# A change to a kernel

A Trainium2 kernel in Tile. Each change is traced through the code before it is run; then its result is given, and at the end why.

## The inputs

From the reference program:

~~~python
D_MODEL = 1024
BATCH = 1
SEQ = 256
DEPTH = 1
PLE_DIM = 256
DIFF_HEADS = 4
DIFF_HEAD_DIM = 64
DIFF_WIDTH = DIFF_HEADS * 2 * DIFF_HEAD_DIM
MOBA_HEADS = 8
MOBA_HEAD_DIM = 64
MOBA_WIDTH = MOBA_HEADS * MOBA_HEAD_DIM
MOBA_BLOCK = 256
MOBA_TOPK = 3
ROT_DIM = 16
ROPE_THETA = 500000.0
Q_CHUNK = 128
N_BRANCHES = 2
IN_COLS = 4 * DIFF_WIDTH + 4 * MOBA_WIDTH + N_BRANCHES * D_MODEL
EPS = 1e-6
SUBLN_EPS = 1e-5
D_MIX = D_MODEL
HEAD_DIM = 64
NSA_HEADS = 8
NSA_KV_HEADS = 2
NSA_WIDTH = NSA_HEADS * HEAD_DIM
KV_W = NSA_KV_HEADS * HEAD_DIM
CONV_GROUPS = 8
CONV_WIDTH = D_MIX - NSA_WIDTH
CONV_K = 3
CMP_BLK = 32
CMP_STRIDE = 16
SEL_BLK = 64
SEL_TOPN = 8
WINDOW = 512
Q_BLK = 64
FORCE_SCORE = 1e4
REL_BUCKETS = 32
REL_MAX_DIST = 128
PEER_HEADS = 8
PEER_NKEYS = 128
PEER_EXPERTS = PEER_NKEYS * PEER_NKEYS
PEER_QDIM = 128
PEER_TOPK = 16
PEER_CHUNK = 128
IN_COLS_2 = sum(IN_SIZES)
SPLIT_POINTS = tuple(int(v) for v in np.cumsum(IN_SIZES)[:-1])
def setup_inputs(seed=0):
    out = dict(first_inputs(seed))
    for name, value in second_inputs(seed + 1).items():
        if name != "x":
            out[name + "_2"] = value
    return out
def setup_inputs(seed=0):
    import zlib
    import numpy as np
    out = dict(_drawn_inputs(seed))
    spreads = {}
    factors = {'norm_g': 4.678,
     'lambda_k1': 6.171,
     'lambda_q2': 6.301,
     'lambda_k2': 2.765,
     'subln_g': 8.0,
     'ln_ffn_g_2': 4.019,
     'cmp_pe_k_2': 8.0,
     'cmp_pe_v_2': 3.416,
     'norm_attn_g_2': 4.507,
     'norm_conv_g_2': 4.831}
    for name, (base, spread) in spreads.items():
        noise = np.random.default_rng([zlib.crc32(name.encode()), seed]).standard_normal(out[name].shape)
        drawn = base * np.exp(spread * noise) if base else spread * noise
        out[name] = __import__('jax').numpy.asarray(drawn.astype(out[name].dtype))
    for name, factor in factors.items():
        out[name] = (out[name] * factor).astype(out[name].dtype)
    return out
~~~

## The kernel

This version passes the check below. Parts that the changes do not touch are left out, as marked.

~~~python
import math
from contextlib import ExitStack
import numpy as np
import concourse.bass as bass
import concourse.tile as tile
from concourse import mybir
from concourse._compat import with_exitstack
F32 = mybir.dt.float32
F32R = mybir.dt.float32r
U32 = mybir.dt.uint32
AF = mybir.ActivationFunctionType
OP = mybir.AluOpType
AX = mybir.AxisListType
PSUM = bass.MemoryType.PSUM
DRAM = bass.MemoryType.DRAM
P = 128
S = 256
D = 1024
NT = 2
KD = 8
BIG = 1e30
LAM0 = 0.8 - 0.6 * math.exp(-0.3 * 0)
C_ID = 0
C_MASK = C_ID + 128
C_COS = C_MASK + 256
C_SIN = C_COS + 32
C_IOTA = C_SIN + 32
C_I16 = C_IOTA + 128
C_TOK = C_I16 + 16
C_BLK = C_TOK + 1
C_ROW = C_BLK + 8
C_END = C_ROW + 1
def _bucket(dist):
    n = np.maximum(dist, 0)
    r = np.log(np.maximum(n, 1).astype(np.float32) / np.float32(16)) / np.float32(math.log(8.0))
    large = 16 + (r * np.float32(16)).astype(np.int32)
    return np.where(n < 16, n, np.minimum(large, 31))
# ... lines 38 to 63 left out
G_NORM, G_MIX, G_FFN = 0, 8, 16
G_NA, G_NC = 24, 28
G_CONV = 32
G_BM = 44
G_SUB = G_BM + 48
G_PE = G_SUB + 1
G_END = G_PE + 32
R_FG, R_LNF, R_C, R_LAM = 0, 1024, 2048, 3072
R_END = 3072 + 256
SLOT = [0, 4, 1, 5, 2, 6, 3, 7]
def _chunk(w):
    k = w.shape[0] // P
    return w.reshape(k, P, w.shape[1]).transpose(1, 0, 2)
def _prep(a):
# ... lines 78 to 126 left out
    o["keys"] = kb.reshape(P, 8, 2 * P)
    o["u"] = a["peer_u_2"][0].reshape(P, P, KD, P).transpose(1, 3, 2, 0)
    o["v"] = a["peer_v_2"][0].reshape(P, P, D).transpose(1, 0, 2)
    o["cst"], o["oh"] = _consts()
    return {k: np.ascontiguousarray(v, np.float32) for k, v in o.items()}
class Even:
    def __init__(self, pool):
        self.pool = pool
    def tile(self, shape, dtype, **kw):
        n = int(np.prod(shape[1:]))
        if n % 16 == 0:
            return self.pool.tile(shape, dtype, **kw)
        t = self.pool.tile([shape[0], -(-n // 16) * 16], dtype, **kw)[:, :n]
        if len(shape) == 2:
            return t
        names = "abc"[:len(shape) - 1]
        return t.rearrange(f"p ({' '.join(names)}) -> p {' '.join(names)}", **dict(zip(names, shape[1:])))
@with_exitstack
def tile_block(ctx, tc, d, out, NK=40, CONV="0.2 0.2 1.1 1.1 1.2", K1=4, M0=7, MR=65, ML=8, MQ=40, WB=3, NTAIL=3, WARM=7):
    nc = tc.nc
    V, A, G, T = nc.vector, nc.scalar, nc.gpsimd, nc.tensor
    uid = [0]
    def nm(s):
        uid[0] += 1
        return f"{s}_{uid[0]}"
    const = Even(ctx.enter_context(tc.tile_pool(name="const", bufs=1)))
    wp = Even(ctx.enter_context(tc.tile_pool(name="wp", bufs=3)))
    dram = ctx.enter_context(tc.tile_pool(name="dram", bufs=1, space=DRAM))
    psum = ctx.enter_context(tc.tile_pool(name="psum", bufs=1, space=PSUM))
    def gp():
        return psum.tile([P, 512], F32, name=nm("pg"), tag="pg", bufs=3)
    def sp():
        return psum.tile([P, 512], F32, name=nm("sc"), tag="sc", bufs=3)
    po_n = [0]
    def op_():
        po_n[0] += 1
        return psum.tile([P, 512], F32, name=nm("po"), tag=f"po{po_n[0] % 2}", bufs=1)
    def oa_():
        return psum.tile([P, 512], F32, name=nm("po"), tag="po0", bufs=1)
    ga_n = [0]
    def ga_():
        ga_n[0] += 1
        if ga_n[0] % 4 == 0:
            return psum.tile([P, 512], F32, name=nm("pg"), tag="po1", bufs=1)
        return gp()
    outer = ExitStack()
    xp = Even(outer.enter_context(tc.tile_pool(name="xp", bufs=1)))
    small = outer.enter_context(tc.tile_pool(name="small", bufs=3))
    x = xp.tile([P, NT, D], F32, name="x")
    cst = const.tile([P, C_END], F32, name="cst")
    cols = const.tile([P, G_END], F32, name="cols")
# ... lines 178 to 180 left out
    nc.scalar.dma_start(cols, d["cols"])
    ident = cst[:, C_ID:C_ID + P]
    maskD = cst[:, C_MASK:C_MASK + 2 * P]
    ones = const.tile([P, 1], F32, name="ones")
    V.memset(ones, 1.0)
    edge = ctx.enter_context(tc.tile_pool(name="edge", bufs=1, side="right"))
    mhalf = edge.tile([P, 24], F32, name="mhalf")
    V.memset(mhalf, -0.5)
    modc = const.tile([P, 48], F32, name="modc")
    hThi = const.tile([P, KD, S], F32R, name="hThi")
    hTlo = const.tile([P, KD, S], F32R, name="hTlo")
    gt_d = dram.tile([2, D], F32, name="gt_d")
    g1_d = dram.tile([P, P, P], F32, name="g1_d")
    g_flat = g1_d.rearrange("i j (t o) -> (i j t) o", o=1)
    cB = xp.tile([P, D], F32, name="cB")
    gt1B = xp.tile([P, D], F32, name="gt1B")
    bias = xp.tile([P, 8, S], F32, name="bias")
    r1 = xp.tile([P, 32], F32, name="r1")
    z_ = bias[:, 0, :]
    V.memset(z_, 0.0)
    for _ in range(WARM):
        T.matmul(op_()[:, 0:S], z_[:, 0:P], z_, start=True, stop=True)
    def keep_warm(n, bank):
        t = bank()
        for _ in range(n):
            tc.keep_in_program_order(T.matmul(t[:, 0:S], ident, maskD, start=True, stop=True))
    def rsq(out_ap, ss, n, eps, pool=None):
        w = ss.shape[-1]
        t = (pool or small).tile([P, 8], F32, name=nm("rv"), tag="rv")
        G.tensor_scalar(t[:, :w], ss, 1.0 / n, eps, op0=OP.mult, op1=OP.add)
        G.tensor_tensor(out_ap, t[:, :w], mhalf[:, :w], op=OP.pow)
    def split(src, hi, lo, lo_eng=None):
        A.activation(hi, src, AF.Copy)
        (lo_eng or V).tensor_tensor(lo, src, hi.bitcast(F32), op=OP.subtract)
    mod_rate = [M0, 0, MR]
    wt_n, mod_pool, mod_left = [0], [], [ML]
    def wtile(src, n=1024, lo_eng=None, parts=1):
        f = wp.tile([P, 1024], F32, name=nm("wf"), tag="wf", bufs=4)
        nc.sync.dma_start(f[:, :n], src)
        h = wp.tile([P, 1024], F32R, name=nm("wh"), tag="wh", bufs=3)
        l = wp.tile([P, 1024], F32R, name=nm("wl"), tag="wl", bufs=3)
        for i in range(parts):
            c_ = slice(i * n // parts, (i + 1) * n // parts)
            split(f[:, c_], h[:, c_], l[:, c_], lo_eng)
        wt_n[0] += 1
        if mod_pool and len(mod_order) > mod_left[0] and (wt_n[0] - mod_rate[0]) * mod_rate[2] >= 100 * (49 - mod_rate[1] - len(mod_order)):
            mod_step(mod_pool[0])
        return h, l
    def mm3(dst, lh, ll, k, tt, h, l, first, last):
        t = slice(tt * P, tt * P + P)
        c = 0
        for p in dst if isinstance(dst, list) else [dst]:
            w = h.shape[-1] // len(dst) if isinstance(dst, list) else h.shape[-1]
            p, hh, l_ = p[:, :w], h[:, c:c + w], l[:, c:c + w]
            T.matmul(p, lh[:, k, t], hh, start=first, stop=False)
            T.matmul(p, lh[:, k, t], l_, start=False, stop=False)
            T.matmul(p, ll[:, k, t], hh, start=False, stop=last)
            c += w
    def gemm_nat(pst, src, lh, ll, nk=KD, n=512, last=True, w0=None):
        for kp in range(nk // 2):
            h, l = w0 if w0 and kp == 0 else wtile(src[:, 2 * kp:2 * kp + 2, :].rearrange("p a b -> p (a b)"), 2 * n)
            for kk in range(2):
                k = 2 * kp + kk
                o = slice(n * kk, n * kk + n)
                for tt in range(NT):
                    mm3(pst[tt], lh, ll, k, tt, h[:, o], l[:, o], k == 0, last and k == nk - 1)
    def pieces(n, g):
        for tt in range(NT):
            ps = g[tt] if isinstance(g[tt], list) else [g[tt]]
            w = 512 // len(ps)
            for i, p in enumerate(ps):
                c = 512 * n + w * i
                yield tt, n + i, n == 1 and i == len(ps) - 1, p[:, :w], slice(c, c + w)
    def gemm_tail(pst, src, lh, ll, k0, nk, first, last):
        ws = [wtile(src[:, 2 * kp:2 * kp + 2, :].rearrange("p a b -> p (a b)")) for kp in range(2)]
        for tt in range(NT):
            for i, p in enumerate(pst[tt] if isinstance(pst[tt], list) else [pst[tt]]):
                w = 512 // (len(pst[tt]) if isinstance(pst[tt], list) else 1)
                for kk in range(4):
                    h, l = ws[kk // 2]
                    o = slice(512 * (kk % 2) + w * i, 512 * (kk % 2) + w * i + w)
                    mm3(p, lh, ll, k0 + kk, tt, h[:, o], l[:, o], first and kk == 0, last and kk == 3)
    def gemm_T(pst, src, lo_eng=None, parts=1):
        for kp in range(KD // 2):
            h, l = wtile(src[:, 2 * kp:2 * kp + 2, :].rearrange("p a b -> p (a b)"), lo_eng=lo_eng, parts=parts)
            for kk in range(2):
                k = 2 * kp + kk
                for b in range(4):
                    o = slice(512 * kk + 128 * b, 512 * kk + 128 * b + 128)
                    dst = pst[b // 2][:, (b % 2) * S:(b % 2) * S + S]
                    T.matmul(dst, h[:, o], hThi[:, k, :], start=(k == 0 and b % 2 == 0), stop=False,
                             skip_group_check=True)
                    T.matmul(dst, h[:, o], hTlo[:, k, :], start=False, stop=False, skip_group_check=True)
                    T.matmul(dst, l[:, o], hThi[:, k, :], start=False, stop=(k == KD - 1 and b % 2 == 1),
                             skip_group_check=True)
    def transpose_rows(tp, src, nk, emit, step=3, between=None):
        for g0 in range(0, nk // 2, step):
            ks = range(g0, min(g0 + step, nk // 2))
            ts = {k2: tp() for k2 in ks}
            for tt in range(NT):
                for k2 in ks:
                    for kk in range(2):
                        k = 2 * k2 + kk
                        T.transpose(ts[k2][:, kk * S + tt * P:kk * S + tt * P + P], src(tt)[:, k * P:k * P + P], ident)
                if between and g0 == 0:
                    between(tt)
            for k2 in ks:
                for kk in range(2):
                    emit(2 * k2 + kk, ts[k2][:, kk * S:kk * S + S])
    def emit_scaled(hi, lo, sc_of):
        def f(k, p):
            s = sc_of(k)
            A.activation(hi[:, k, :], p, AF.Copy, scale=s)
            V.scalar_tensor_tensor(lo[:, k, :], p, s, hi[:, k, :].bitcast(F32), op0=OP.mult, op1=OP.subtract)
        return f
    def emit_affine(pool, ca, cb):
        def f(k, p):
            t = pool.tile([P, S], F32, name=nm("hf"), tag="hf", bufs=2)
            A.activation(t, p, AF.Identity, scale=modc[:, ca + k:ca + k + 1], bias=modc[:, cb + k:cb + k + 1])
            V.tensor_copy(hThi[:, k, :], t)
            V.tensor_tensor(hTlo[:, k, :], t, hThi[:, k, :].bitcast(F32), op=OP.subtract)
        return f
    def norm_T(pool, src, tt, ca, cb, tag="hf"):
        t_ = slice(tt * P, tt * P + P)
        for g0 in range(0, KD, 4):
            ts = sp()
            hf = pool.tile([P, 4, P], F32, name=nm("hf"), tag=tag, bufs=2)
            for kk in range(4):
                k = g0 + kk
                T.transpose(ts[:, kk * P:kk * P + P], src[:, k * P:k * P + P], ident)
            for kk in range(4):
                k = g0 + kk
                A.activation(hf[:, kk, :], ts[:, kk * P:kk * P + P], AF.Identity, scale=modc[:, ca + k:ca + k + 1],
                             bias=modc[:, cb + k:cb + k + 1])
            V.tensor_copy(hThi[:, g0:g0 + 4, t_], hf)
            V.tensor_tensor(hTlo[:, g0:g0 + 4, t_], hf, hThi[:, g0:g0 + 4, t_].bitcast(F32), op=OP.subtract)
    mod_order = [*range(8, 16), *range(0, 8), *range(16, 24), *range(32, 40), *range(24, 32), *range(40, 48)]
    def mod_step(wk):
        j = mod_order.pop(0)
        w = wk.tile([P, D], F32, name=nm("wm"), tag="wm", bufs=WB)
        tc.keep_in_program_order(nc.sync.dma_start(w, d["w_mod"][j]))
        tc.keep_in_program_order(
            V.scalar_tensor_tensor(w, w, 0.5, cB, op0=OP.mult, op1=OP.mult, accum_out=modc[:, j:j + 1]))
        if j % 8 == 7:
            mod_done(j - 7)
    def mod_done(lo):
        m = modc[:, lo:lo + 8]
        V.tensor_tensor(m, m, cols[:, G_BM + lo:G_BM + lo + 8], op=OP.add)
        if lo in (8, 32):
            gcol = G_MIX if lo == 8 else G_FFN
            V.scalar_tensor_tensor(m, m, 1.0, cols[:, gcol:gcol + 8], op0=OP.add, op1=OP.mult)
        if lo in (16, 40):
            nc.gpsimd.dma_start(gt_d[int(lo == 40)].rearrange("(k p) -> p k", p=P), m)
            if lo == 16:
                nc.gpsimd.dma_start(gt1B, gt_d[0:1, :].broadcast_to([P, D]))
    with ExitStack() as sa:
        pa = Even(sa.enter_context(tc.tile_pool(name="pa", bufs=1)))
        wk = Even(sa.enter_context(tc.tile_pool(name="wk", bufs=2)))
        w0 = wtile(d["w_in"][0][:, 0:2, :].rearrange("p a b -> p (a b)"), parts=2)
        first = iter([sp, sp, sp, oa_])
        transpose_rows(lambda: next(first)(), lambda tt: x[:, tt, :], KD,
                       emit_scaled(hThi, hTlo, lambda k: cols[:, G_NORM + k:G_NORM + k + 1]), 4)
        st = pa.tile([P, 8], F32, name="st")
        sq = wk.tile([P, D], F32, name="sq", tag="sq", bufs=1)
        r = pa.tile([P, NT], F32, name="r")
        rq = pa.tile([P, NT], F32, name="rq")
        rh = pa.tile([P, NT], F32, name="rh")
        def norm_x():
            nc.sync.dma_start(cst[:, P:C_END], d["cst"][:, P:C_END])
            for tt in range(NT):
                A.activation(sq, x[:, tt, :], AF.Square, accum_out=st[:, tt:tt + 1])
            rsq(r, st[:, 0:2], D, 1e-6)
            V.tensor_scalar(rq, r, -0.125, None, op0=OP.mult)
            V.tensor_scalar(rh, r, 0.5, None, op0=OP.mult)
        fg = pa.tile([P, D], F32, name="fg")
        lam = pa.tile([P, 4], F32, name="lam")
        nlam = pa.tile([P, 1], F32, name="nlam")
        def late_loads():
            rows = wk.tile([P, 256], F32, name="rows", tag="nat", bufs=2)
            tc.keep_in_program_order(nc.sync.dma_start(rows, d["rows"][0:1, R_LAM:R_LAM + 256].broadcast_to([P, 256])))
            tc.keep_in_program_order(nc.sync.dma_start(cB, d["rows"][0:1, R_C:R_C + D].broadcast_to([P, D])))
            lt = wk.tile([P, 128], F32, name="lt", tag="jk")
            V.scalar_tensor_tensor(lt[:, 0:64], rows[:, 0:64], 1.0, rows[:, 64:128], op0=OP.mult, op1=OP.mult,
# ... lines 364 to 370 left out
            V.scalar_tensor_tensor(cB, sq, 1.0, cB, op0=OP.add, op1=OP.mult)
            mod_pool.append(wk)
        def proj(ci, consume):
            g = [ga_() for _ in range(NT)]
            gemm_nat(g, d["w_in"][ci], hThi, hTlo, w0=None if ci else w0)
            if ci == 0:
                norm_x()
            for tt in range(NT):
                consume(tt, g[tt])
        cs = cst[:, C_COS:C_COS + 32].rearrange("p (t e) -> p t e", t=NT)
        sn = cst[:, C_SIN:C_SIN + 32].rearrange("p (t e) -> p t e", t=NT)
        def rope(nat, tt):
            v = nat[:, tt, :].rearrange("p (h e) -> p h e", e=64)
            t1 = wk.tile([P, 8, 16], F32, name=nm("t1"), tag="t1")
            t2 = wk.tile([P, 8, 16], F32, name=nm("t2"), tag="t2")
            b = lambda a: a[:, tt, None, :].to_broadcast([P, 8, a.shape[-1]])
            V.tensor_tensor(t1, v[:, :, 0:16], b(cs), op=OP.mult)
            V.tensor_tensor(t2[:, :, 0:8], v[:, :, 8:16], b(sn[:, :, 0:8]), op=OP.mult)
            V.tensor_tensor(t2[:, :, 8:16], v[:, :, 0:8], b(sn[:, :, 8:16]), op=OP.mult)
            V.tensor_tensor(v[:, :, 0:16], t1, t2, op=OP.add)
        def qk(ci, scl, emit):
            nat = wk.tile([P, NT, 512], F32, name=nm("nat"), tag="nat", bufs=2)
            def c(tt, g):
                A.activation(nat[:, tt, :], g, AF.Copy, scale=scl[:, tt:tt + 1])
                rope(nat, tt)
            proj(ci, c)
            transpose_rows(sp, lambda tt: nat[:, tt, :], 4, emit)
        def qk_pair(ci, name):
            t = pa.tile([P, 3, 4, S], F32, name=name, tag="big", bufs=2)
            G.memset(t[64:128, 0], 0.0)
            G.memset(t[0:64, 1], 0.0)
            def eq(k, p):
                A.activation(t[0:64, 0, k, :], p[0:64, :], AF.Copy)
                V.tensor_copy(t[64:128, 1, k, :], p[64:128, :])
            def ek(k, p):
                A.activation(t[:, 2, k, :], p, AF.Copy)
            qk(ci, rq, eq)
            qk(ci + 1, r, ek)
            return t
        def scores(t, j, tt, sums, j0):
            nk = (tt + 1) * P
            s = sp()
            pm = wk.tile([P, 2, S], F32, name=nm("pm"), tag="pm", bufs=3)
            mn = small.tile([P, 2], F32, name=nm("mn"), tag="mn")
# ... lines 415 to 425 left out
        def transp_p(srcs, tt):
            t = sp()
            n = len(srcs) * (tt + 1)
            for i in range(n):
                s_, kk = srcs[i // (tt + 1)], i % (tt + 1)
                T.transpose(t[:, i * P:i * P + P], s_[:, kk * P:kk * P + P], ident)
            w = wk.tile([P, 4, P], F32, name=nm("wT"), tag="wT", bufs=2)
            A.activation(w[:, :n, :], t[:, :n * P].rearrange("p (a b) -> p a b", b=P), AF.Copy)
            return w
        def rel_bias():
            oh = pa.tile([33, 384], F32, name="oh")
            nc.gpsimd.dma_start(oh, d["oh"])
            rel = pa.tile([33, 8], F32, name="rel")
            nc.gpsimd.dma_start(rel, d["rel"])
            e8 = dram.tile([8, 384], F32, name="e8")
            er = dram.tile([P, 8, 384], F32, name="er")
            t = op_()
            T.matmul(t[0:8, :384], rel, oh, start=True, stop=True)
            e_ = pa.tile([8, 384], F32, name="e_")
# ... lines 445 to 451 left out
        dv = pa.tile([P, NT, 512], F32, name="dv")
        proj(2, lambda tt, g: A.activation(dv[:, tt, :], g, AF.Copy, scale=r[:, tt:tt + 1]))
        oan = pa.tile([P, NT, 512], F32, name="oan")
        ca = pa.tile([P, NT, 4], F32, name="ca")
        for tt in range(NT):
            sums = small.tile([P, 8], F32, name=nm("sums"), tag="sums")
            po = oa_()
            nk = (tt + 1) * P
            for h in range(4):
                pm = scores(dqk, h, tt, sums, 2 * h)
                rs = small.tile([P, 2], F32, name=nm("rs"), tag="rs")
# ... lines 463 to 471 left out
            ss = small.tile([P, 4], F32, name=nm("ss"), tag="ss")
            for h in range(4):
                jk = wk.tile([P, P], F32, name=nm("jk"), tag="jk")
# ... lines 475 to 479 left out
        mv = pa.tile([P, NT, 4, 2, P], F32, name="mv")
        G.memset(mv, 0.0)
        def mv_c(tt, g):
            gv = g.rearrange("p (j m e) -> p j m e", j=4, m=2)
            for m in range(2):
                A.activation(mv[:, tt, :, m, 64 * m:64 * m + 64], gv[:, :, m, :], AF.Copy, scale=r[:, tt:tt + 1])
        proj(5, mv_c)
        rel_bias()
        obn = pa.tile([P, NT, 512], F32, name="obn")
        for tt in range(NT):
            sums = small.tile([P, 8], F32, name=nm("sums"), tag="sums")
# ... lines 491 to 498 left out
            rs = small.tile([P, 8], F32, name=nm("rs8"), tag="rs8")
# ... lines 500 to 504 left out
        def silu_gate(tt, g, dst):
            th = wk.tile([P, 512], F32, name=nm("th"), tag="th")
            A.activation(th, g, AF.Tanh, scale=rh[:, tt:tt + 1])
            V.scalar_tensor_tensor(th, th, 1.0, g, op0=OP.add, op1=OP.mult)
            G.tensor_tensor(dst[:, tt, :], dst[:, tt, :], th, op=OP.mult)
        def diff_gate(tt, g):
            silu_gate(tt, g, oan)
            V.tensor_tensor(oan[:, tt, :].rearrange("p (h e) -> p h e", e=P),
                            oan[:, tt, :].rearrange("p (h e) -> p h e", e=P),
                            ca[:, tt, :, None].to_broadcast([P, 4, P]), op=OP.mult)
        proj(6, diff_gate)
        proj(7, lambda tt, g: silu_gate(tt, g, obn))
        obhi = pa.tile([P, 8, S], F32R, name="obhi")
        oblo = pa.tile([P, 8, S], F32R, name="oblo")
        subc = pa.tile([P, 1], F32, name="subc")
        V.tensor_scalar(subc, cols[:, G_SUB:G_SUB + 1], 0.5 * (1.0 - LAM0), None, op0=OP.mult)
        half = pa.tile([P, 1], F32, name="half")
        V.memset(half, 0.5)
        tc.keep_in_program_order(nc.sync.dma_start(fg, d["rows"][0:1, R_FG:R_FG + D].broadcast_to([P, D])))
        pT = pa.tile([P, 2, S], F32, name="pT")
        nc.gpsimd.dma_start(pT, d["pT"])
        pThi = pa.tile([P, 2, S], F32R, name="pThi")
        pTlo = pa.tile([P, 2, S], F32R, name="pTlo")
        split(pT, pThi, pTlo)
        ple = pa.tile([P, NT, D], F32, name="ple")
        def ple_half(n):
            g = [ga_() for _ in range(NT)]
            gemm_nat(g, d["w_ple"][n], pThi, pTlo, nk=2)
            for tt in range(NT):
                A.activation(ple[:, tt, n * 512:n * 512 + 512], g[tt], AF.Copy)
        sg = [pa.tile([P, NT, D], F32, name=f"sg{a_}", tag="big", bufs=2) for a_ in range(2)]
# ... lines 536 to 567 left out
        s1 = pa.tile([P, NT, 3], F32, name="s1")
        s2 = pa.tile([P, NT, 3], F32, name="s2")
        y = sg[0]
        r12 = pa.tile([P, NT], F32, name="r12")
        sv = pa.tile([P, NT, 3, 2], F32, name="sv")
        for n in range(2):
# ... lines 574 to 583 left out
            for tt, i, last, p, c_ in pieces(n, g):
                xs = x[:, tt, c_]
                w = xs.shape[-1]
                th = wk.tile([P, 512], F32, name=nm("th"), tag="th")[:, :w]
# ... lines 588 to 596 left out
                if last:
                    v3 = small.tile([P, 1], F32, name=nm("v3"), tag="v3")
# ... lines 599 to 609 left out
        for tt in range(NT):
# ... lines 611 to 613 left out
    def zero_gates(zero, n):
        return nc.gpsimd.dma_start(g1_d.rearrange("i j t -> i (j t)")[:, 1024 * n:1024 * n + 1024].rearrange("i (a b) -> i a b", b=512),
                                   zero[:, None, :].to_broadcast([P, 2, 512]))
    with ExitStack() as sb:
        pb = Even(sb.enter_context(tc.tile_pool(name="pb", bufs=1)))
        wk = Even(sb.enter_context(tc.tile_pool(name="wkb", bufs=2)))
        cw1 = pb.tile([P, 2, 16, 64], F32, name="cw1")
        cw2 = pb.tile([P, 256], F32, name="cw2")
        zero = pb.tile([P, 512], F32, name="zero")
        G.memset(zero, 0.0)
        def proj_T(ci, consume):
            g = [gp(), gp()]
            gemm_T(g, d["w_in2"][ci])
            for b in range(4):
                consume(b, g[b // 2][:, (b % 2) * S:(b % 2) * S + S])
        vp = pb.tile([P, NT, 2, 2, P], F32, name="vp")
        G.memset(vp, 0.0)
        gate = pb.tile([P, NT, 24], F32, name="gate")
# ... lines 632 to 635 left out
        for tt in range(NT):
# ... lines 637 to 643 left out
        for tt in range(NT):
# ... lines 645 to 649 left out
        kvT = pb.tile([P, 4, S], F32, name="kvT")
# ... lines 651 to 656 left out
        qT = pb.tile([P, 4, S], F32, name="qT")
        proj_T(1, lambda b, p: A.activation(qT[:, b, :], p, AF.Copy, scale=-0.125))
        qp = pb.tile([P, 2, 4, S], F32, name="qp")
# ... lines 660 to 663 left out
        blk = pb.tile([P, 2, 16, 32], F32, name="blk")
        for i in range(2):
            V.tensor_copy(blk[:, i, :, 30], cols[:, G_PE + 16 * i:G_PE + 16 * i + 16])
            for b in range(2):
                src = kvT[64 * b:64 * b + 64, i, :].rearrange("p (n jj jp) -> p jp jj n", jj=8, jp=2)
                for jp in range(2):
                    for hf in range(2):
# ... lines 671 to 673 left out
                        else:
                            A.activation(dst, src[:, jp, :, hf:hf + 15], AF.Copy)
        t = sp()
        for i in range(2):
            for j in range(16):
                T.matmul(t[0:31, 64 * i:64 * i + 64], blk[:, i, j, 0:31], cw1[:, i, j, :], start=(j == 0), stop=(j == 15))
        pcs = pb.tile([32, P], F32, name="pcs")
        V.tensor_copy(pcs[0:31, :], t[0:31, 0:P])
        t = sp()
        T.transpose(t[:, 0:31], pcs[0:31, :], ident[0:31, 0:31])
        ga = pb.tile([P, 32], F32, name="ga")
        gb = pb.tile([P, 30], F32, name="gb")
# ... lines 686 to 693 left out
        gl = pb.tile([P, 30], F32, name="gl")
        V.tensor_scalar(gl, gb, 0.5, None, op0=OP.mult)
        t = sp()
        for b in range(2):
            T.matmul(t[:, 16 * b:16 * b + 15], cw2[0:64, P * b:P * b + P], gl[0:64, 15 * b:15 * b + 15],
                     start=True, stop=True)
        kcb = pb.tile([P, 2, 16], F32, name="kcb")
        V.memset(kcb, 0.0)
        V.tensor_copy(kcb[:, :, 0:15], t[:, 0:32].rearrange("p (b n) -> p b n", b=2)[:, :, 0:15])
        rep = pb.tile([P, 4, 2, 16], F32, name="rep")
        V.memset(rep, 0.0)
        for b in range(2):
            V.tensor_copy(rep[64:128, :, b, 0:15], gl[64:128, None, 15 * b:15 * b + 15].to_broadcast([64, 4, 15]))
        t = sp()
        T.matmul(t[:, 0:64], rep[64:128].rearrange("p j b n -> p (j b n)"), cw2[64:128, 0:64], start=True, stop=True)
        vcn = pb.tile([P, 64], F32, name="vcn")
        V.tensor_copy(vcn, t[:, 0:64])
        vbd = pb.tile([P, 8, 64], F32, name="vbd")
        V.tensor_tensor(vbd, vcn[:, None, :].to_broadcast([P, 8, 64]),
                        cst[:, C_BLK:C_BLK + 8][:, :, None].to_broadcast([P, 8, 64]), op=OP.mult)
        cbias = pb.tile([P, NT, 8, 16], F32, name="cbias")
# ... lines 715 to 717 left out
        cp = pb.tile([P, NT, 8, 16], F32, name="cp")
        s = sp()
        for tt in range(NT):
            for j in range(4):
# ... lines 722 to 726 left out
        cm = pb.tile([P, NT, 8], F32, name="cm")
        V.tensor_reduce(cm, cp, axis=AX.X, op=OP.min)
        for tt in range(NT):
            V.tensor_tensor(cp[:, tt], cp[:, tt], cm[:, tt, :, None].to_broadcast([P, 8, 16]), op=OP.subtract)
        A.activation(cp, cp, AF.Exp, scale=-1.0)
        csm = pb.tile([P, NT, 8], F32, name="csm")
        V.tensor_reduce(csm, cp, axis=AX.X, op=OP.add)
        g3 = gate.rearrange("p t (h c) -> p t c h", c=3)
        c0 = pb.tile([P, NT, 8], F32, name="c0")
# ... lines 736 to 738 left out
        oa = pb.tile([P, NT, 512], F32, name="oa")
        h64 = lambda a: a.rearrange("p (h e) -> p h e", e=64)
        for tt in range(NT):
            t = sp()
            T.transpose(t[:, 0:P], cp[:, tt].rearrange("p h n -> p (h n)"), ident)
            ct = wk.tile([P, P], F32, name=nm("ct"), tag="ct")
            V.tensor_copy(ct, t[:, 0:P])
            po = op_()
            T.matmul(po, ct, vbd.rearrange("p h e -> p (h e)"), start=True, stop=True)
            V.tensor_tensor(h64(oa[:, tt, :]), h64(po), c0[:, tt, :, None].to_broadcast([P, 8, 64]), op=OP.mult)
        mxhi = pb.tile([P, KD, S], F32R, name="mxhi")
        mxlo = pb.tile([P, KD, S], F32R, name="mxlo")
        zc = pb.tile([P, 4, S], F32, name="zc")
        z = pb.tile([P, 4, S + 2], F32, name="z")
        yc = pb.tile([P, 4, S], F32, name="yc")
        G.memset(z[:, :, 0:2], 0.0)
        def conv_0():
            proj_T(2, lambda b, p: A.activation(zc[:, b, :], p, AF.Copy))
        def conv_1():
            proj_T(3, lambda b, p: V.tensor_tensor(z[:, b, 2:], zc[:, b, :], p, op=OP.mult))
        def conv_2():
            for b in range(4):
                w_ = lambda k: cols[:, G_CONV + 3 * b + k:G_CONV + 3 * b + k + 1]
                G.tensor_scalar(yc[:, b, :], z[:, b, 0:S], w_(0), None, op0=OP.mult)
                for k in (1, 2):
                    V.scalar_tensor_tensor(yc[:, b, :], z[:, b, k:k + S], w_(k), yc[:, b, :], op0=OP.mult, op1=OP.add)
        def conv_3():
            proj_T(4, lambda b, p: V.tensor_tensor(yc[:, b, :], yc[:, b, :], p, op=OP.mult))
        def conv_4():
            A.activation(zc, yc, AF.Square)
            t = sp()
            V.tensor_tensor(zc[:, 0:2, :], zc[:, 0:2, :], zc[:, 2:4, :], op=OP.add)
            V.tensor_tensor(zc[:, 0, :], zc[:, 0, :], zc[:, 1, :], op=OP.add)
            for tt in range(NT):
                T.matmul(t[:, tt:tt + 1], zc[:, 0, tt * P:tt * P + P], ones, start=True, stop=True)
            sc = pb.tile([P, NT], F32, name="sc")
            V.tensor_copy(sc, t[:, 0:NT])
            rc = pb.tile([P, NT], F32, name="rc")
            rsq(rc, sc, 512, 1e-6)
            rcb = sp()[:, 0:S]
            for tt in range(NT):
                T.transpose(rcb[:, tt * P:tt * P + P], rc[:, tt:tt + 1].to_broadcast([P, P]), ident)
            for b in range(4):
                s_ = cols[:, G_NC + b:G_NC + b + 1]
# ... lines 783 to 787 left out
        for tt in range(NT):
            nk = (tt + 1) * P
            sums = small.tile([P, 8, 2], F32, name=nm("sm2"), tag="sm2")
            po = [op_(), op_()]
            for j in range(4):
                mn = small.tile([P, 2, 2], F32, name=nm("mn2"), tag="mn2")
                for b in range(2):
                    h = 2 * j + b
                    s = sp()
                    for w in range(2):
                        T.matmul(s[:, w * S:w * S + nk], qp[:, b, j, tt * P:tt * P + P], kvT[:, 2 + w, 0:nk],
                                 start=True, stop=True)
                    pm = wk.tile([P, 2, S], F32, name=nm("pm"), tag="pm", bufs=4)
                    for w in range(2):
# ... lines 802 to 804 left out
                        A.activation(pm[:, w, :nk], pm[:, w, :nk], AF.Exp, bias=mn[:, b, w:w + 1], scale=-1.0,
                                     accum_out=sums[:, h, w:w + 1])
                    t = sp()
                    n = 2 * (tt + 1)
                    for i in range(n):
                        w, kk = divmod(i, tt + 1)
                        T.transpose(t[:, i * P:i * P + P], pm[:, w, kk * P:kk * P + P], ident)
                    wt = wk.tile([P, 4, P], F32, name=nm("wT"), tag="wT", bufs=4)
                    (A.copy if b else V.tensor_copy)(wt[:, :n, :], t[:, :n * P].rearrange("p (a b) -> p a b", b=P))
                    for w in range(2):
                        for kk in range(tt + 1):
                            T.matmul(po[w][:, j * P:j * P + P], wt[:, w * (tt + 1) + kk, :], vp[:, kk, w, b, :],
                                     start=(b == 0 and kk == 0), stop=(b == 1 and kk == tt))
                for k, at in enumerate(CONV.split()):
                    if at == f"{tt}.{j}":
                        conv[k]()
                for n in range(2):
                    tc.keep_in_program_order(zero_gates(zero, 8 * tt + 2 * j + n))
            cf = small.tile([P, 8, 2], F32, name=nm("cf"), tag="cf")
            V.reciprocal(cf, sums)
            V.tensor_tensor(cf, cf, gate[:, tt, :].rearrange("p (h c) -> p h c", c=3)[:, :, 1:3], op=OP.mult)
            for w in range(2):
                tm = wk.tile([P, 512], F32, name=nm("tm"), tag="tm")
                V.tensor_tensor(h64(tm), h64(po[w]), cf[:, :, w:w + 1].to_broadcast([P, 8, 64]), op=OP.mult)
                V.tensor_tensor(oa[:, tt, :], oa[:, tt, :], tm, op=OP.add)
        for k, at in enumerate(CONV.split()):
            if at == "e":
                conv[k]()
        ra = pb.tile([P, NT], F32, name="ra")
        sa_ = pb.tile([P, NT], F32, name="sa_")
        for tt in range(NT):
            jk = wk.tile([P, 512], F32, name=nm("tm"), tag="tm")
            A.activation(jk, oa[:, tt, :], AF.Square, accum_out=sa_[:, tt:tt + 1])
            rsq(ra[:, tt:tt + 1], sa_[:, tt:tt + 1], 512, 1e-6)
            V.tensor_scalar(oa[:, tt, :], oa[:, tt, :], ra[:, tt:tt + 1], None, op0=OP.mult)
        transpose_rows(sp, lambda tt: oa[:, tt, :], 4,
                       emit_scaled(mxhi, mxlo, lambda k: cols[:, G_NA + k:G_NA + k + 1]))
        y = pb.tile([P, NT, D], F32, name="y")
        s1 = pb.tile([P, NT, 3], F32, name="s1b")
        sv = pb.tile([P, NT, 3], F32, name="svb")
        rn = pb.tile([P, NT], F32, name="rn")
        while mod_order:
            mod_step(wk)
        mod_pool.clear()
        g2 = [[gp(), gp()], [op_(), [op_(), gp()]]]
        for n in range(2):
            gemm_nat(g2[n], d["w_out2"][n][:, K1:K1 + 4, :], mxhi[:, K1:K1 + 4, :], mxlo[:, K1:K1 + 4, :], nk=4, last=False)
        for n in range(2):
            c_ = slice(n * 512, n * 512 + 512)
            gemm_tail(g2[n], d["w_out2"][n][:, 4 - K1:8 - K1, :], mxhi, mxlo, 4 - K1, KD, False, True)
            for tt, i, last, p, c_ in pieces(n, g2[n]):
                xs = x[:, tt, c_]
                tm = wk.tile([P, 512], F32, name=nm("tm"), tag="tm")[:, :xs.shape[-1]]
# ... lines 858 to 862 left out
                if last:
                    G.tensor_tensor(rn[:, tt:tt + 1], sv[:, tt, i:i + 1], mhalf[:, 0:1], op=OP.pow)
                    V.tensor_scalar(y[:, tt, 0:512], x[:, tt, 0:512], rn[:, tt:tt + 1], None, op0=OP.mult)
                    A.activation(y[:, tt, 512:1024], x[:, tt, 512:1024], AF.Copy, scale=rn[:, tt:tt + 1])
        keep_warm(4, sp)
        transpose_rows(sp, lambda tt: y[:, tt, :], KD, emit_affine(wk, 32, 24), between=lambda tt: keep_warm(3 - 2 * tt, sp))
        mod_pool.clear()
        x2_d = dram.tile([P, NT, D], F32, name="x2_d")
        nc.scalar.dma_start(x2_d, x)
    outer.close()
    with ExitStack() as sc_:
        pc = Even(sc_.enter_context(tc.tile_pool(name="pc", bufs=1)))
        act_d = dram.tile([P - NK, P, S], F32, name="act_d")
        iT = pc.tile([P, 2, P], F32, name="iT")
        gTh = pc.tile([P, P], F32R, name="gTh")
        gTl = pc.tile([P, P], F32, name="gTl")
        gb = pc.tile([P, P, P], F32, name="gb")
        ixr = pc.tile([P, 8, 16], U32, name="ixr")
        gtr = pc.tile([P, 8, 16], F32, name="gtr")
        po_ = Even(sc_.enter_context(tc.tile_pool(name="poh", bufs=1, side="right")))
# ... lines 883 to 886 left out
        for i in range(P // 4):
            order.append((a_ if a_ and (i + 1) * na // (P // 4) > i * na // (P // 4) else b_).pop(0))
        vseq = [g4 + k for g4 in order for k in range(4)]
        assert sorted(vseq) == list(range(P))
        def u_load(i):
            f = wp.tile([P, 1024], F32, name=nm("wf"), tag="wf", bufs=4)
            nc.sync.dma_start(f, d["u"][i].rearrange("p a b -> p (a b)") if i < P else d["v"][vseq[i - P]])
            h = wp.tile([P, 1024], F32R, name=nm("wh"), tag="wh", bufs=3)
            A.activation(h, f, AF.Copy)
            return f, h
        def u_low(f, h):
            l = wp.tile([P, 1024], F32R, name=nm("wl"), tag="wl", bufs=3)
            V.tensor_tensor(l, f, h.bitcast(F32), op=OP.subtract)
            return h, l
        def u_mm(h, l):
            p = sp()[:, 0:S]
            for k in range(KD):
                o = slice(k * P, k * P + P)
                T.matmul(p, h[:, o], hThi[:, k, :], start=(k == 0), stop=False)
                T.matmul(p, h[:, o], hTlo[:, k, :], start=False, stop=False)
                T.matmul(p, l[:, o], hThi[:, k, :], start=False, stop=(k == KD - 1))
            return p
        kept = []
        def u_act(i, p):
            if i >= P - NK:
                A.activation(kept[0][:, i - P + NK, :], p, AF.Gelu_apprx_tanh)
                return
            a_ = pc.tile([P, S], F32, name=nm("act"), tag="act", bufs=2)
            A.activation(a_, p, AF.Gelu_apprx_tanh)
            nc.scalar.dma_start(act_d[i], a_)
        sr = ExitStack()
        pr = Even(sr.enter_context(tc.tile_pool(name="pr", bufs=1, side="right")))
        rk = Even(sr.enter_context(tc.tile_pool(name="rk", bufs=2, side="right")))
        keys = pr.tile([P, 8, 2 * P], F32, name="keys")
        nc.scalar.dma_start(keys, d["keys"])
        pq = pr.tile([P, 8, S], F32, name="pq")
        sco = pr.tile([P, NT, 8, 2, P], F32, name="sco")
        for n in range(2):
            g = [gp(), gp()] if n else [op_(), op_()]
            gemm_T(g, d["wq"][n], V, 2 - n)
            for b in range(2):
                A.activation(pq[:, 4 * n + 2 * b:4 * n + 2 * b + 2, :], g[b].rearrange("p (a t) -> p a t", a=2), AF.Copy)
        for tt in (1, 0):
# ... lines 930 to 940 left out
        NC = 4 * 16 + 12 * 4
        SYNC = mybir.DependencyInfo(mybir.DependencyClass.Sync, mybir.DependencyReason.DATA)
        def top16(src, vv, ii, tag, w):
            V.max(vv[:, 0:8], src)
            V.max_index(ii[:, 0:8], vv[:, 0:8], src)
            t2 = rk.tile([P, w], F32, name=nm(tag), tag=tag)
            V.match_replace(t2, vv[:, 0:8], src, -3e38)
            V.max(vv[:, 8:16], t2)
            V.max_index(ii[:, 8:16], vv[:, 8:16], t2)
        scat = {}
        def scatter(h):
            for j in range(16):
                q_ = nc.gpsimd.indirect_dma_start(g_flat, bass.IndirectOffsetOnAxis(ap=ixr[:, h, j:j + 1], axis=0),
                                                  gtr[:, h, j:j + 1], None, compute_op=OP.add).ins
                prev = scat.get(h - 1, [])
                for o_ in prev:
                    tc.add_manual_dep(q_, o_.name, SYNC, reason="a head after the one before")
                tc.declare_no_dep(q_, group="scat", keep=prev, reason="other cells")
                tc.add_to_no_dep_group("scat", q_)
                tc.stamp_issue_order_token(q_, "gates")
                scat.setdefault(h, []).append(q_)
        def turn(sel):
            t = gp()[:, 0:384].rearrange("p (i t) -> p i t", i=3)
            for i in range(3):
                T.transpose(t[:, i, :], sel[:, i].rearrange("p h s -> p (h s)"), ident)
            A.activation(iT, t[:, 0:2], AF.Copy)
            A.activation(gTh, t[:, 2, :], AF.Copy)
            V.tensor_tensor(gTl, t[:, 2, :], gTh.bitcast(F32), op=OP.subtract)
            done.append(0)
        def route(tt, heads, sel):
            n = len(heads)
            H = slice(heads[0], heads[0] + n)
            vals = rk.tile([P, 8, 2, 16], F32, name=nm("vals"), tag="vals", bufs=1)
            idx = rk.tile([P, 8, 2, 16], U32, name=nm("idx"), tag="idx", bufs=1)
            tv = rk.tile([P, 8, 16], F32, name=nm("tv"), tag="tv")
            ti = rk.tile([P, 8, 16], U32, name=nm("ti"), tag="ti", bufs=1)
            te = rk.tile([P, 8, 16], F32, name=nm("te"), tag="te")
            idf = rk.tile([P, 8, 2, 16], F32, name=nm("idf"), tag="idf", bufs=1)
            ab = rk.tile([P, 2, 8, 16], U32, name=nm("ab"), tag="ab", bufs=1)
            abf = rk.tile([P, 2, 8, 16], F32, name=nm("abf"), tag="abf", bufs=1)
            cand = rk.tile([P, 8, NC], F32, name=nm("cand"), tag="cand", bufs=1)
            def half(k, p_):
                top16(sco[:, tt, heads[k], p_, :], vals[:, k, p_, :], idx[:, k, p_, :], "mr", P)
            def sums(k0, m):
                for a0, na_, nb in ((0, 4, 16), (4, 12, 4)):
                    V.tensor_tensor(cand[:, k0:k0 + m, 16 * a0:16 * a0 + na_ * nb].rearrange("p k (a b) -> p k a b", b=nb),
                                    vals[:, k0:k0 + m, 0, a0:a0 + na_, None].to_broadcast([P, m, na_, nb]),
                                    vals[:, k0:k0 + m, 1, None, 0:nb].to_broadcast([P, m, na_, nb]), op=OP.add)
            def both(k):
                top16(cand[:, k, :], tv[:, k, :], ti[:, k, :], "mc", NC)
            def places():
                V.tensor_tensor(te[:, :n], tv[:, :n], tv[:, :n, 0:1].to_broadcast([P, n, 16]), op=OP.subtract)
                V.tensor_copy(idf[:, :n], idx[:, :n])
                V.tensor_scalar(ab[:, 0, :n], ti[:, :n], 4, None, op0=OP.logical_shift_right)
                V.tensor_scalar(ab[:, 1, :n], ti[:, :n], 2, None, op0=OP.logical_shift_right)
                V.scalar_tensor_tensor(abf[:, 0, :n], ab[:, 1, :n], -12.0, ab[:, 0, :n], op0=OP.add, op1=OP.max)
                V.tensor_scalar(abf[:, 1, :n], abf[:, 0, :n], 4.0, 48.0, op0=OP.mult, op1=OP.add)
                V.scalar_tensor_tensor(abf[:, 1, :n], abf[:, 0, :n], 16.0, abf[:, 1, :n], op0=OP.mult, op1=OP.min)
                V.tensor_tensor(abf[:, 1, :n], ti[:, :n], abf[:, 1, :n], op=OP.subtract)
                later.append(lambda: A.activation(te[:, :n], te[:, :n], AF.Exp))
            def pick(p_, k0, m):
                k_ = slice(k0, k0 + m)
                e_ = rk.tile([P, 4, 16, 16], F32, name=nm("eq"), tag="eq")[:, :m]
                V.tensor_tensor(e_, abf[:, p_, k_, :, None].to_broadcast([P, m, 16, 16]),
                                i16[:, None, None, :].to_broadcast([P, m, 16, 16]), op=OP.is_equal)
                V.tensor_tensor(e_, e_, idf[:, k_, p_, None, :].to_broadcast([P, m, 16, 16]), op=OP.mult)
                V.tensor_reduce(sel[:, p_, heads[0] + k0:heads[0] + k0 + m, :], e_, axis=AX.X, op=OP.add)
            def share():
                zs = rk.tile([P, 8], F32, name=nm("zs"), tag="zs")
# ... lines 1010 to 1016 left out
                f = rk.tile([P, 8, 16], F32, name=nm("cf"), tag="cf", bufs=1)
# ... lines 1018 to 1037 left out
        def g_prep(t4):
            t_ = slice(4 * t4, 4 * t4 + 4)
            oh = [po_.tile([P, 4, P], F32R if i == 0 else F32, name=nm("oh"), tag=f"oh{i}", bufs=2) for i in range(2)]
            for i, o in enumerate(oh):
                V.tensor_tensor(o, iota[:, None, :].to_broadcast([P, 4, P]),
                                iT[:, i, t_, None].to_broadcast([P, 4, P]), op=OP.is_equal)
            gates.append(lambda: g_gate(t4, oh))
        def g_gate(t4, oh):
            b = po_.tile([P, 4, 2, P], F32R, name=nm("ohg"), tag="ohg", bufs=2)
            for q_ in range(4):
                for i, g_ in enumerate((gTh.bitcast(F32), gTl)):
                    A.activation(b[:, q_, i, :], oh[1][:, q_, :], AF.Copy, scale=g_[:, 4 * t4 + q_:4 * t4 + q_ + 1])
            later.append(lambda: g_mm(t4, oh[0], b))
        def g_mm(t4, o, b):
            for q0 in (0, 2):
                pt = ga_().rearrange("p (t c i) -> p t c i", t=2, c=2)
                for q_ in range(2):
                    T.matmul(pt[:, q_].rearrange("p c i -> p (c i)"), o[:, q0 + q_, :],
                             b[:, q0 + q_].rearrange("p c i -> p (c i)"), start=True, stop=True)
                later.append(lambda pt=pt, t=4 * t4 + q0: V.tensor_reduce(
                    gb[:, :, t:t + 2], pt.rearrange("p t c i -> p i t c"), axis=AX.X, op=OP.add))
# ... lines 1059 to 1062 left out
        def g_load():
            if g_todo:
                i2 = g_todo.pop(0)
                g_ = pw.tile([P, 4, P], F32, name=nm("gl"), tag="gl", bufs=3)
                q_ = nc.gpsimd.dma_start(g_, g1_d[:, i2:i2 + 4, :]).ins
                keep = scat[7] if not gls and i2 == vseq[0] else []
                for o_ in keep:
                    tc.add_manual_dep(q_, o_.name, SYNC, reason="all gates are in")
                tc.declare_no_dep(q_, group="scat", keep=keep, reason="the first load waited for all")
                tc.stamp_issue_order_token(q_, "gates")
                gls.update((i2 + k, g_[:, k, :]) for k in range(4))
        def a_load():
            if a_todo:
                i2 = a_todo.pop(0)
                a_ = pw.tile([P, 2, S], F32, name=nm("actl"), tag="actl", bufs=3)
                q_ = nc.gpsimd.dma_start(a_, act_d[i2:i2 + 2].rearrange("i p t -> p i t")).ins
                tc.stamp_issue_order_token(q_, "gates")
                acts.update((i2 + k, a_[:, k, :]) for k in range(2))
        def w_mul(i2):
            w = pw.tile([P, S], F32, name=nm("w"), tag="w", bufs=2)
            a_ = acts.pop(i2) if i2 < P - NK else kept[0][:, i2 - P + NK, :]
            V.tensor_tensor(w[:, 0:P], a_[:, 0:P], gb[:, i2, :], op=OP.mult)
            V.tensor_tensor(w[:, P:S], a_[:, P:S], gls.pop(i2), op=OP.mult)
            ws[i2] = w
            if i2 < P - NK and i2 % 2:
                a_load()
            if i2 % 4 == 3:
                g_load()
        def w_split(i2):
            wh = pw.tile([P, S], F32R, name=nm("wwh"), tag="wwh", bufs=3)
            wl = pw.tile([P, S], F32R, name=nm("wwl"), tag="wwl", bufs=3)
            split(ws.pop(i2), wh, wl)
            wts[i2] = (wh, wl)
        def w_step():
            if not ws and wq_:
                w_mul(wq_.pop(0))
            if ws:
                k = next(iter(ws))
                if wq_:
                    w_mul(wq_.pop(0))
                w_split(k)
        prep = [u_low(*u_load(0)), u_low(*u_load(1))]
        done = []
        sel1 = pr.tile([P, 2, 8, 16], F32, name="sel1")
        sel0 = pr.tile([P, 3, 8, 16], F32, name="sel0")
# ... lines 1108 to 1113 left out
        for i in range(P):
# ... lines 1115 to 1138 left out
            if nxt is None and pw is None and done:
                sr.close()
                pk = Even(sg_.enter_context(tc.tile_pool(name="pk", bufs=1)))
                kept.append(pk.tile([P, NK, S], F32, name="kept"))
                pw = Even(sg_.enter_context(tc.tile_pool(name="pw", bufs=1, side="right")))
# ... lines 1144 to 1150 left out
        def v_mm(tt, n, h, l, wh, wl, first, last):
            t_ = slice(tt * P, tt * P + P)
            c_ = slice(512 * n, 512 * n + 512)
            T.matmul(pO[tt][n], wh[:, t_], h[:, c_], start=first, stop=False)
            T.matmul(pO[tt][n], wh[:, t_], l[:, c_], start=False, stop=False)
            T.matmul(pO[tt][n], wl[:, t_], h[:, c_], start=False, stop=last)
# ... lines 1157 to 1172 left out
        for i in range(4):
            f = wp.tile([P, 1024], F32, name=nm("wf"), tag="wf", bufs=4)
# ... lines 1175 to 1179 left out
        jk = pw.tile([P, 512], F32, name="jkf")
        st = pw.tile([P, NT, 2], F32, name="stf")
        rf = pw.tile([P, NT], F32, name="rf")
        root = 1.0 / math.sqrt(D)
        def bank(tt, n, ks):
            for k in ks:
                v_mm(tt, n, *tail[k], False, k == NTAIL - 1)
        def resid(tt, n):
            y, p = yf[tt], pO[tt][n]
            c_ = slice(512 * n, 512 * n + 512)
            V.tensor_tensor(p, p, gt2[:, c_], op=OP.mult)
            V.tensor_tensor(y[:, c_], p, y[:, c_], op=OP.add)
            A.activation(jk, y[:, c_], AF.Square, scale=root, accum_out=st[:, tt, n:n + 1])
        def mean(tt, i):
            V.tensor_scalar(st[:, tt, i:i + 1], st[:, tt, i:i + 1], st[:, tt, i - 1:i] if i else 1e-6, None, op0=OP.add)
        def root_(tt, i):
            G.tensor_tensor(rf[:, tt:tt + 1], st[:, tt, i:i + 1], mhalf[:, 0:1], op=OP.pow)
        def gain(tt, n):
            c_ = slice(512 * n, 512 * n + 512)
            G.tensor_tensor(yf[tt][:, c_], yf[tt][:, c_], lnf[:, c_], op=OP.mult)
        def out_a(tt, n):
            c_ = slice(512 * n, 512 * n + 512)
            A.activation(yf[tt][:, c_], yf[tt][:, c_], AF.Copy, scale=rf[:, tt:tt + 1])
            nc.scalar.dma_start(out[tt * P:tt * P + P, c_], yf[tt][:, c_])
        def out_v(tt, n):
            c_ = slice(512 * n, 512 * n + 512)
            V.scalar_tensor_tensor(yf[tt][:, c_], yf[tt][:, c_], rf[:, tt:tt + 1], lnf[:, c_], op0=OP.mult, op1=OP.mult)
            nc.sync.dma_start(out[tt * P:tt * P + P, c_], yf[tt][:, c_])
# ... lines 1208 to 1230 left out
_OUTS = [((1, 256, 1024), "float32")]
def kernel(**inputs):
# ... lines 1233 to 1238 left out
    for name, a in _prep(inputs).items():
        arrays[f"in_{name}_dram"] = a
        aps[name] = nc.dram_tensor(f"in_{name}_dram", a.shape, _mybir.dt.from_np(a.dtype), kind="ExternalInput").ap()
    shape, dtype = _OUTS[0]
    out = nc.dram_tensor("out_0_dram", shape, _mybir.dt.from_np(np.dtype(dtype)), kind="ExternalOutput").ap()
# ... lines 1244 to 1248 left out
~~~

## The check

Each version is built for the chip and then run in the instruction-level simulator with its race detector on. The run must end, and the outputs must be finite and agree with the reference within bounds. A version can fail by a data race, a semaphore race, a deadlock, NaN or inf, wrong values, a read of memory that it has not written, or a refusal by the build. The simulator fills memory that was never written with NaN and refuses most reads of bytes that still belong to an earlier tile. Tile gives a tile its slot at its first write; tiles of one tag take their slots in the order in which the code first writes them, while other ready work may be reordered; a deadlock over slots is found when the kernel is built. The race detector takes semaphore waits and drains, with what follows from them, as order. Queue order serves between TensorE's matmuls and transposes, except in the row-tile case below; on another engine it does not order a compute instruction's write after an earlier compute instruction's read, whatever the distance. It also counts as data races, when nothing orders them, two engines on one PSUM bank and 32-partition quadrant, reads included; two matmuls from different row tiles of one tiling mode into one bank and quadrant; and two Pool instructions in which different Q7 cores both read or both write the same 16 partitions, the cores being counted from each operand's start partition. A wait on an engine's compute instruction covers its earlier compute instructions. Most reads of SBUF or PSUM bytes last written under another tensor's name are refused, padding included.

## Change 1, to the kernel above

~~~diff
--- before.py
+++ after.py
@@ -281,9 +281,11 @@
                 for k2 in ks:
                     for kk in range(2):
                         k = 2 * k2 + kk
-                        T.transpose(ts[k2][:, kk * S + tt * P:kk * S + tt * P + P], src(tt)[:, k * P:k * P + P], ident)
-                if between and g0 == 0:
-                    between(tt)
+                        i_ = T.transpose(ts[k2][:, kk * S + tt * P:kk * S + tt * P + P], src(tt)[:, k * P:k * P + P], ident)
+                        if between and g0 == 0:
+                            tc.keep_in_program_order(i_)
+                if between and g0 == tt == 0:
+                    between()
             for k2 in ks:
                 for kk in range(2):
                     emit(2 * k2 + kk, ts[k2][:, kk * S:kk * S + S])
@@ -865,7 +867,7 @@
                     V.tensor_scalar(y[:, tt, 0:512], x[:, tt, 0:512], rn[:, tt:tt + 1], None, op0=OP.mult)
                     A.activation(y[:, tt, 512:1024], x[:, tt, 512:1024], AF.Copy, scale=rn[:, tt:tt + 1])
         keep_warm(4, sp)
-        transpose_rows(sp, lambda tt: y[:, tt, :], KD, emit_affine(wk, 32, 24), between=lambda tt: keep_warm(3 - 2 * tt, sp))
+        transpose_rows(sp, lambda tt: y[:, tt, :], KD, emit_affine(wk, 32, 24), between=lambda: keep_warm(3, sp))
         mod_pool.clear()
         x2_d = dram.tile([P, NT, D], F32, name="x2_d")
         nc.scalar.dma_start(x2_d, x)
~~~

### Trace

1. The diff, hunk by hunk.
 - In `transpose_rows` the result of `T.transpose` is now named `i_`, and when `between` is given and `g0 == 0` it goes through `tc.keep_in_program_order(i_)`. This touches the TensorE order of the first group of transposes, into the `ts` tiles.
 - The call `between(tt)`, made after each `tt`, becomes `between()`, made only when `g0 == tt == 0`.
 - The caller's lambda changes from `keep_warm(3 - 2 * tt, sp)` to `keep_warm(3, sp)`. The second burst, one matmul into another "sc" tile after `tt == 1`, disappears.

2. Which callers are reached? The other printed calls pass no `between`: `lambda: next(first)()` with step 4, the `qk` call, and the `oa` call. There `if between and g0 == 0` is false, so their instructions are unchanged. Only the call over `y` with `KD` changes. The lambda now takes no argument and `between()` passes none, so they agree.

3. Operands and indices. The transposes keep the operands `y[:, tt, k*P:k*P+P]` and `ident`, and the targets `kk*S + tt*P`. `keep_warm` still writes `t[:, 0:S]` from `ident` and `maskD`, both loaded long before. Its results are read by nobody, so losing the one-matmul burst takes no value or wait from a consumer. No value fault appears here.

4. Slots at the entry. `sp()` gives tag "sc" with `bufs=3`, one [P, 512] F32 tile, or 2 KiB per partition, each. `keep_warm(4, sp)` makes W0, written four times and released after its last matmul. `transpose_rows` has `nk // 2 = 4` and step 3, so the groups are g0 = 0 with ks 0, 1, 2 and g0 = 3 with ks 3. `ts = {k2: tp() for k2 in ks}` names ts0, ts1, ts2; slots come at first write.

5. Trip tt = 0 by hand. Transposes for k = 0 and 1 go to ts0, k = 2 and 3 to ts1, and k = 4 and 5 to ts2, at columns 0:128 and 256:384. Earlier "sc" users have their own releases, and W0 is released without waiting on any later work. After the sixth transpose ts0, ts1 and ts2 hold all three slots.

6. Then `between()` runs `keep_warm(3, sp)`, whose `t = bank()` is W1, a fourth "sc" tile. First writes follow code order within a tag, so W1 comes after ts2. Which tile must be released for W1? One of ts0 to ts2. Their last readers are the `emit(...)` calls, after the `tt` loop: `A.activation(t, p, AF.Identity, ...)` for each half `ts[k2][:, kk*S:kk*S+S]`. Each half is 256 columns, of which the `tt == 1` transposes write the second 128.

7. Trip tt = 1. The release of ts0 therefore waits on its emits, and these on the tt = 1 transposes for k = 0 and 1. Can those run before W1's matmuls? In the version before, yes: they were not kept, so the scheduler could issue them while W1 waited for a slot, then emit and free ts0. Now every one of them is passed to `tc.keep_in_program_order`, as is each matmul in `keep_warm`. In the code the three W1 matmuls stand between the tt = 0 and tt = 1 transposes, all on TensorE, so the kept order places the tt = 1 transposes after W1.

8. Does any line break that loop? W1 first write waits for a release of ts0, ts1 or ts2; that release waits for emits; the emits wait for the tt = 1 transposes; those are kept behind W1's matmuls. A fourth slot would break it, but `bufs=3` is fixed, and `bank` is `sp`, the same tag as `tp`. The second group's ts3 comes later and frees nothing. The loop is on every schedule, since it needs no timing. The body of `keep_in_program_order` is not printed; its name and use are taken to mean order among the kept instructions of an engine, and a global order would include the same edge.

9. Remaining places. `mod_step` also keeps DMA and VectorE instructions in order, but `while mod_order` has drained it earlier, so those precede. `zero_gates` also comes earlier. Same-bank hazards between matmuls and ScalarE reads are tracked by Tile, and nothing there is reached first.

10. Weighing. The only fault found is the slot cycle in steps 6 to 8, certain on every schedule if the kept order holds, and met when the build schedules slots. The remaining doubt is the unseen meaning of that builder call. The forecast is a deadlock reported while the kernel is built.

Verdict before the run: it deadlocks (chance of passing: 5 in 100).

### Result

The version deadlocked.

~~~text
DeadlockException: Deadlock detected!
Tile sc_723_4001 (needed by I-4002, InstMatmult from kernel.py::206) is waiting for a slot of tag 'sc' of pool 'psum' (bufs=3); all of that tag's slots are held by sc_720_3992, sc_721_3993, sc_722_3994.
Tile wh_745_4177 (needed by I-4179, InstActivation from kernel.py::213) is waiting for a slot of tag 'wh' of pool 'wp' (bufs=3); all of that tag's slots are held by wh_736_4081, wh_739_4113, wh_742_4145.
Tile wf_758_4301 (needed by I-4302, InstDMACopy from kernel.py::219) is waiting for a slot of tag 'wf' of pool 'wp' (bufs=4); all of that tag's slots are held by wf_744_4175, wf_749_4211, wf_752_4241, wf_755_4271.
If the tiles on a line above must be live at the same time, raise bufs= for their tag or give some of them another tag.
  line 1246, in kernel: with _tile.TileContext(nc) as tc:
~~~

## Trying a fix

Steps 6 to 8 found it: `sc_723_4001`, needed by matmul I-4002, is W1; `sc_720_3992`, `sc_721_3993` and `sc_722_3994` are ts0 to ts2. W1 needs a slot outside "sc"; `gp` gives one from finished "pg" banks without changing the `po_n` parity.

~~~diff
--- before.py
+++ after.py
@@ -868,5 +868,5 @@
                     A.activation(y[:, tt, 512:1024], x[:, tt, 512:1024], AF.Copy, scale=rn[:, tt:tt + 1])
         keep_warm(4, sp)
-        transpose_rows(sp, lambda tt: y[:, tt, :], KD, emit_affine(wk, 32, 24), between=lambda: keep_warm(3, sp))
+        transpose_rows(sp, lambda tt: y[:, tt, :], KD, emit_affine(wk, 32, 24), between=lambda: keep_warm(3, gp))
         mod_pool.clear()
         x2_d = dram.tile([P, NT, D], F32, name="x2_d")
~~~

W1 now waits only for a "pg" tile of `g2`, whose readers feed `y` and depend on no transpose of `y`, so the kept order has no cycle. The `wh` and `wf` waits are likely queued behind it. A later `gp` tile that takes W1's slot waits for W1's release and reopens the bank with `start=True`; W1 is never read. The bank count stays unchanged. What remains is a hidden ordering conflict with kept instructions in left-out lines, judged unlikely. Chance of passing: 90 in 100.

The patched version passed the check.

The pass confirms that a "pg" slot ends the cycle. The patch cures the fault for the check, and was not run on a chip. It keeps the pinned burst and undoes nothing; the burst now takes a slot from `g2`. "whose readers feed `y`" guesses at left-out lines: the loop over `pieces(n, g2[n])` is printed, the reads of `p` are not. No printed place shows the same slip.

## Why change 1 failed

The deciding rule is that a tile whose tag has `bufs=3`, with every slot held, waits for a release; it comes from the code and the message. That keeping holds the `tt == 1` transposes behind the burst is read from the name and borne out by the result. In the kernel before, the burst used `sp` too, but those transposes were unkept and could go ahead, so that emits freed a slot.

On a chip. The build stops while the instructions are being ordered, so no program exists and nothing reaches a chip.

The trace in hindsight. The forecast was right, and steps 6 to 8 decided it. Their counts hold: three `ts` tiles from step 3, three slots, six transposes per `tt`. Step 8 rested on a guess about `keep_in_program_order`, whose body is not printed; the failing result, with the pass of the patched version, bears out that the burst stays before the `tt == 1` transposes. Step 3's "loaded long before" rests on left-out lines for `ident`, while the load of `maskD` is printed in `norm_x`. No second fault showed.

To carry over. When instructions on one engine are newly pinned to program order, count the tiles of one tag that are live at each pinned first write. If a pinned instruction needs a slot and every release that could give it one waits, directly or through readers, for a later pinned instruction that is kept behind it, the build deadlocks.
